# A change to a kernel

A Trainium2 kernel in raw Bass for eight cores. Each change is traced through the code before it is run; then its result is given, and at the end why.

## The inputs

From the reference program:

~~~python
D_MODEL = 1024
BATCH = 16
SEQ = 2048
DEPTH = 2
A_GROUPS = 8
A_GROUP_DIM = D_MODEL // 16
A_DIM = A_GROUPS * A_GROUP_DIM
B_GROUPS = 8
B_GROUP_DIM = D_MODEL // 16
B_DIM = B_GROUPS * B_GROUP_DIM
MIX_DIM = A_DIM + B_DIM
IN_EVEN = 2 * A_DIM + 3 * B_DIM
A_CONV_WIDTH = 31
B_CONV_WIDTH = 3
CHUNK = 128
C_GROUPS = 8
C_GROUP_DIM = D_MODEL // 8
C_DIM = C_GROUPS * C_GROUP_DIM
D_FF = 4 * D_MODEL
N_EVEN = (DEPTH + 1) // 2
N_ODD = DEPTH // 2
RMS_EPS = 1e-6
LN_EPS = 1e-5
kernel_name = "hybrid_conformer_shortconv_gmlp_trunk"
def setup_inputs(seed: int = 0) -> dict:
    key = jax.random.key(seed)
    ks = iter(jax.random.split(key, 32))
    def nrm(shape, scale):
        return jax.random.normal(next(ks), shape, jnp.float32) * scale
    def gain(shape):
        return 1.0 + nrm(shape, 0.02)
    d = D_MODEL
    return {
        "x": nrm((BATCH, SEQ, d), 1.0),
        "ev_norm_g": gain((N_EVEN, d)),
        "ev_w_in": nrm((N_EVEN, d, IN_EVEN), d ** -0.5),
        "ev_conv_a_w": nrm((N_EVEN, A_CONV_WIDTH, A_DIM), A_CONV_WIDTH ** -0.5),
        "ev_conv_a_b": nrm((N_EVEN, A_DIM), 0.02),
        "ev_ln_a_g": gain((N_EVEN, A_DIM)),
        "ev_ln_a_b": nrm((N_EVEN, A_DIM), 0.02),
        "ev_conv_b_w": nrm((N_EVEN, B_CONV_WIDTH, B_DIM), B_CONV_WIDTH ** -0.5),
        "ev_w_out": nrm((N_EVEN, MIX_DIM, d), MIX_DIM ** -0.5),
        "od_norm_g": gain((N_ODD, d)),
        "od_w_in": nrm((N_ODD, d, 2 * C_DIM), d ** -0.5),
        "od_b_in": nrm((N_ODD, 2 * C_DIM), 0.02),
        "od_ln_v_g": gain((N_ODD, C_DIM)),
        "od_ln_v_b": nrm((N_ODD, C_DIM), 0.02),
        "od_w_s": nrm((N_ODD, C_GROUPS, CHUNK, CHUNK), CHUNK ** -0.5),
        "od_b_s": gain((N_ODD, C_GROUPS, CHUNK)),
        "od_w_out": nrm((N_ODD, C_DIM, d), C_DIM ** -0.5),
        "mlp_norm_g": gain((DEPTH, d)),
        "mlp_w1": nrm((DEPTH, d, D_FF), d ** -0.5),
        "mlp_w2": nrm((DEPTH, D_FF, d), D_FF ** -0.5),
        "final_norm_g": gain((d,)),
    }
~~~

## The kernel

This version passes the check below. Parts that the changes do not touch are left out, as marked.

~~~python
import contextlib
from collections import namedtuple
import numpy as np
import concourse.bass as bass
import concourse.mybir as mybir
from concourse.bass_utils import run_bass_kernel_spmd
F32 = mybir.dt.float32
BF16 = mybir.dt.bfloat16
AF = mybir.ActivationFunctionType
ALU = mybir.AluOpType
NCORES = 8
TOK = 4096
T = 1024
NTB = 8
NSLOT = 5
N_MT = 4
RMS_EPS = 1e-6
LN_EPS = 1e-5
SM_G = 0
SM_CB = 40
SM_BU = 52
SM_LNGV = 60
SM_LNBV = 68
SM_CAB = 76
SM_LNG = 92
SM_LNB = 108
SM_N = 124
class Signal:
    def __init__(self, sem, step, known):
        self.sem, self.step, self.known = sem, step, known
        self.n = 0
        self.at = {}
        self.seen = {}
    def done(self, key):
        self.n += self.step
        self.at[key] = self.n
        return self.step
    def __getitem__(self, key):
        return self.known.get(key, 1)
    def last(self, keys):
        return max(keys, key=lambda k: self[k])
    def news(self, who, key):
        if self.seen.get(who, 0) >= self[key]:
            return False
        self.seen[who] = self[key]
        return True
Step = namedtuple("Step", "do key bank piece buf col", defaults=(None, None, None, None))
UNIQUE = ([("ev_in", c) for c in range(5)] + [("ev_out", d) for d in range(2)]
# ... lines 49 to 52 left out
def mlp_pieces(L):
    r = []
    for fq in range(4):
        r += [("w1", L, 2 * fq), ("w1", L, 2 * fq + 1), ("w2", L, fq, 0), ("w2", L, fq, 1)]
    return r
def all_pieces():
    r = list(IN0)
    for mt in range(N_MT):
        r += [("ev_out", d) for d in range(2)] + mlp_pieces(0)
        r += [("od_in", c) for c in (2, 3, 0, 1)] + [("od_out", d) for d in range(2)]
        if mt + 1 < N_MT:
            r += IN0
        r += mlp_pieces(1)
    return r
PIECES = all_pieces()
def fin_in_place(mt, hf, c):
    return (mt, hf) == (N_MT - 1, 0) and c >= 4
class Order:
    def __init__(self):
        self.steps = []
        self.turn = 0
        self.held = set()
        self.used = 0
        self.loaded = 0
        self.slot = {}
        self.n_sig = 0
        self.n_r = 0
        self.whole()
    def add(self, do, *key, **f):
        self.steps.append(Step(do, (do,) + key, **f))
    def bank(self):
        while True:
            b = self.turn % 8
            self.turn += 1
            if b not in self.held:
                return b
    def take(self, n):
        self.used += n
        return list(range(self.used - n, self.used))
    def load(self, slot, old):
        i = self.loaded
        if i < len(PIECES):
            self.loaded += 1
            self.slot[i] = slot
            self.add("w_in", i, piece=i, buf=slot, col=old)
    def release(self, i):
        self.load(self.slot[i], i)
    def sq(self, n, mt, hf, pr):
        self.add("sq", n, mt, hf, pr)
    def acc(self, n, mt, hf, pr):
        self.add("acc", n, mt, hf, pr)
    def sums(self, n, mt, hf):
        self.add("ss", n, mt, hf, bank=self.bank())
    def rows(self, n, mt, hf, cs=range(8)):
        for c in cs:
            self.add("xw", n, mt, hf, c)
    def fin(self, mt, hf):
        for c in range(8):
            self.add("fin", mt, hf, c, buf=c // 2)
    def squares(self, n, mt, hf, pr):
        self.sq(n, mt, hf, pr)
        if n == 4:
            for c in (2 * pr, 2 * pr + 1):
                if not fin_in_place(mt, hf, c):
                    self.add("yg", mt, hf, c)
# ... lines 118 to 177 left out
        mt = N_MT - 1
# ... lines 179 to 205 left out
    def gated(self, do, mt, m, hf, ps, pv):
        bs = self.bank()
        bv = self.bank()
        self.add(do, mt, m, hf, bank=(bs, bv), piece=(ps, pv), buf=self.n_sig % 2)
        self.n_sig += 1
# ... lines 211 to 214 left out
        for hf in range(2):
# ... lines 216 to 228 left out
    def free_gates(self):
        for p in self.gates:
            self.release(p)
    def free_in(self):
        for p in (self.pc, self.pbv, self.pbg):
            self.release(p)
    def b_gates(self, mt, m):
        self.add("c_halo", mt, m)
        for hf in range(2):
            self.gated("cv", mt, m, hf, self.pc, self.pbv)
        self.add("c_halo_out", mt, m)
    def b_in(self, mt, m):
        self.b_gates(mt, m)
        self.add("taps", mt, m)
    def b_out(self, mt, m):
        for hf in range(2):
            self.add("bg", mt, m, hf, bank=self.bank(), piece=self.pbg)
    def b_branch(self, mt, m):
        self.b_in(mt, m)
        self.b_out(mt, m)
    def conv(self, mt, m, pr):
        self.add("conv", mt, m, pr, bank=self.bank(), buf=m if mt == 0 else 0)
    def load_cw(self, mt, m):
        self.add("cw_in", mt, m, buf=m if mt == 0 else 0)
    def ln_sums(self, mt):
        b = self.bank()
        self.add("ln_mm", mt, bank=b)
        self.add("ln_var", mt, bank=b)
    def norm_silu(self, mt, m):
        self.add("ln_norm", mt, m)
        self.silu(mt, m)
    def silu(self, mt, m):
        for i in range(4):
            self.add("silu", mt, 4 * m + i)
    def out(self, mt, first):
        p2 = self.take(2)
# ... lines 265 to 270 left out
        for hf in range(2):
# ... lines 272 to 276 left out
                n += 1
                self.summed(1, mt, hf, d)
                for go in first.get(n, ()):
                    go()
                if hf == 1 and d % 4 == 3:
                    self.release(p2[d // 4])
    def alone(self, mt):
        self.glu(mt, {1: [lambda: self.sq(0, 0, 1, 0), lambda: self.sq(0, 0, 1, 1), lambda: self.acc(0, 0, 1, 1)],
                      2: [lambda: self.sq(0, 0, 1, 2), lambda: self.acc(0, 0, 1, 2), lambda: self.sq(0, 0, 1, 3), lambda: self.acc(0, 0, 1, 3)],
                      3: [lambda: self.sums(0, 0, 1), lambda: self.rows(0, 0, 1)]})
        def conv(m):
            self.conv(mt, m, 0)
            self.conv(mt, m, 1)
        conv(0)
        self.free_gates()
        conv(1)
        self.b_gates(mt, 0)
        self.add("taps", mt, 0)
        conv(2)
        conv(3)
        self.b_gates(mt, 1)
        self.ln_sums(mt)
        self.norm_silu(mt, 0)
        self.add("taps", mt, 1)
        self.b_out(mt, 0)
        self.quadrants(mt, 0)
        self.add("ln_norm", mt, 1)
        self.b_gates(mt, 2)
        self.silu(mt, 1)
        self.b_out(mt, 1)
        self.add("ln_norm", mt, 2)
        self.quadrants(mt, 1)
        self.add("taps", mt, 2)
        self.b_gates(mt, 3)
        self.add("ln_norm", mt, 3)
        self.silu(mt, 2)
        self.quadrants(mt, 2)
        self.silu(mt, 3)
        self.b_out(mt, 2)
        self.add("taps", mt, 3)
        self.b_out(mt, 3)
        self.quadrants(mt, 3)
        self.free_in()
    def quadrants(self, mt, m):
        for g in range(4 * m, 4 * m + 4):
            self.add("to_mixT", mt, g)
    def ahead(self, mt):
        self.glu(mt, {1: [lambda: self.acc(3, mt - 1, 1, 3)], 4: [lambda: self.sums(3, mt - 1, 1)]})
        self.free_gates()
        self.load_cw(mt, 0)
        for m in range(4):
            self.b_branch(mt, m)
        self.free_in()
    def behind(self, mt, side):
        def at(k, fn, *a, **f):
            side.setdefault(k, []).append(lambda: fn(*a, **f))
        for m in range(4):
            fq, t0 = m // 2, (2, 14)[m % 2]
            at((fq, 1, t0), self.conv, mt, m, 0)
            at((fq, 1, t0 + 2), self.conv, mt, m, 1)
            if m < 3:
                at((fq, 1, t0 + 2), self.load_cw, mt, m + 1)
        at((2, 0, 6), self.ln_sums, mt)
        for m in range(4):
            at((2, 0, 9 + 2 * m), self.add, "ln_norm", mt, m)
        for g in range(16):
            at((2, 1, 1 + g), self.add, "silu", mt, g)
        at((2, 1, 16), self.add, "to_mix", mt)
        for m in range(4):
# ... lines 346 to 351 left out
        def u():
            c, hf = uq.pop(0)
            self.add("u", mt, c, hf, bank=self.bank(), piece=up[c // 4])
            if hf == 1 and c % 4 == 3:
                self.release(up[c // 4])
        def sp(tb):
            self.add("sp", mt, tb, bank=(self.bank(), self.bank()), buf=tb % 3)
        def y(tb):
            self.add("y", mt, tb, buf=tb % 3)
# ... lines 361 to 387 left out
        for hf in range(2):
# ... lines 389 to 422 left out
        for mt in range(N_MT):
# ... lines 424 to 426 left out
            def at(k, fn, *a):
                side.setdefault(k, []).append(lambda: fn(*a))
# ... lines 429 to 456 left out
ORDER = Order().steps
def build_program(known=None):
# ... lines 459 to 461 left out
    dram = lambda n, s, k="ExternalInput", dt=F32: nc.dram_tensor(n, s, dt, kind=k).ap()
# ... lines 463 to 469 left out
    with contextlib.ExitStack() as es:
        sb = lambda name, shape, dt=F32: es.enter_context(nc.sbuf_tensor(name, shape, dt))
# ... lines 472 to 487 left out
        ARENA = 97536
        arena = sb("arena", [128, ARENA // 4])
        banks = [es.enter_context(nc.psum_tensor(f"bank{i}", [128, 512], F32)) for i in range(8)]
        def place(off, n, dt=F32):
            nb = n * (2 if dt == BF16 else 4)
            assert off % 4 == 0 and nb % 4 == 0 and off + nb <= ARENA, (off, nb)
            ap = arena[:, off // 4:(off + nb) // 4]
            return ap.bitcast(BF16) if dt == BF16 else ap
        xnT = cols_f[:].bitcast(BF16).rearrange("p (m t) -> p m t", m=8)
        CW, XO, MO, AO = 38912, 48128, 56576, 72960
        hid = [place(16384 * i, 8 * T, BF16).rearrange("p (m t) -> p m t", m=8) for i in range(2)]
        rbuf = [place(32768 + 2048 * i, 512) for i in range(3)]
        cw = [ap.rearrange("p (i q n) -> p i q n", i=4, q=9)
              for ap in (place(CW, 4608, BF16), place(20512, 4608, BF16), cols_f[:, 0:2304].bitcast(BF16), place(MO, 4608, BF16))]
        cc = [place(4096 * i, 1024).rearrange("p (s n) -> p s n", s=4) for i in range(2)]
        sig = [place(8192 + 2048 * i, 512) for i in range(2)]
        cgP = [place(12288 + 4112 * i, 1028).rearrange("p (s n) -> p s n", s=4) for i in range(2)]
        X = place(XO, 16 * 264, BF16).rearrange("p (g n) -> p g n", g=16)
        sgate = place(XO, 4096, BF16).rearrange("p (i m n) -> p i m n", i=4, m=4)
        mixT = place(MO, 8192, BF16).rearrange("p (m t) -> p m t", m=8)
        aP = place(AO, 4096, BF16).rearrange("p (m s n) -> p m s n", m=4, s=4)
        a_conv = place(AO, 4096).rearrange("p (g n) -> p g n", g=16)
        a_alt = [ap.rearrange("p (g n) -> p g n", g=4) for ap in (cols_f[:, 2304:3328], place(34336, 1024))]
        mixA = place(AO, 4096, BF16).rearrange("p (s m n) -> p s m n", s=4, m=4)
        sqb = [[acc[:, i, :].rearrange("p (b n) -> p b n", b=2) for i in range(2)],
               [sqt[i][:, 1, :].rearrange("p (b n) -> p b n", b=2) for i in range(2)]]
        part = sqt[0][:, 0, :]
        ln_alone = [rs[:, 0, 0:256], rs[:, 0, 256:512], rs[:, 1, 0:256]]
        ln_beside = [place(93440 + 1024 * i, 256) for i in range(3)]
        rsm = place(77056, 1024).rearrange("p (f t) -> p f t", f=2)
        xs = [cols_f[:].rearrange("p (c t) -> p c t", c=8), place(0, 8 * 512).rearrange("p (c t) -> p c t", c=8)]
        tsum = sqt[1][:, 0, :].rearrange("p (g n) -> p g n", g=2)
        xn0 = place(81152, 8 * T, BF16).rearrange("p (m t) -> p m t", m=8)
        obuf = [place(81152 + 4096 * i, 1024).rearrange("p (c t) -> p c t", c=2) for i in range(4)]
        zq = cols_f[:].rearrange("p (z r c n) -> p z r c n", z=2, r=4, c=2)
        stage = place(CW, 8 * 512).rearrange("p (c t) -> p c t", c=8)
        uT = place(0, 8 * T, BF16).rearrange("p (m t) -> p m t", m=8)
        yT = place(16384, 8 * T, BF16).rearrange("p (m t) -> p m t", m=8)
        vhat = place(32768, 8 * 1024, BF16).rearrange("p (b c) -> p b c", b=8)
        svb = [place(49152 + 4096 * i, 1024).rearrange("p (g t) -> p g t", g=8) for i in range(3)]
        vbuf = [place(61440 + 4096 * i, 1024) for i in range(2)]
        vtmp = [place(69632 + 2048 * i, 512) for i in range(2)]
        b_v = place(73728, 1024)
        ws_f = place(MO, 1024).rearrange("p (g t) -> p g t", g=8)
        bs_bc = place(MO + 4096, 1024).rearrange("p (g t) -> p g t", g=8)
        ws_t = place(MO + 8192, 512).rearrange("p (g t) -> p g t", g=4)
        ws_n = place(MO + 10240, 1024, BF16)
        ones_f = place(MO + 12288, 128)
        signals = {}
        def signal(name, step=1):
            signals[name] = Signal(es.enter_context(nc.semaphore(name)), step, known.get(name, {}))
            return signals[name]
# ... lines 540 to 547 left out
        laida = signal("laida")
        silus = signal("silus")
        ygained = signal("ygained")
        scaled = signal("scaled")
# ... lines 552 to 563 left out
        gated = signal("gated")
        laid = signal("laid")
        suma = signal("suma")
        lned = signal("lned")
        vsum = signal("vsum")
        vstat = signal("vstat")
        sved = signal("sved")
        ended = signal("ended")
        blked = signal("blked")
        biased = signal("biased")
        summedp = signal("summedp")
        haloed = signal("haloed")
        centred = signal("centred")
        sumq = signal("sumq")
        ys = signal("ys")
        ready = signal("ready")
        vroot = signal("vroot")
        x_in = [[signal(f"x_in{i}_{p}", 16) for p in range(4)] for i in range(2)]
        st_in = signal("st_in", 16)
        w_in = [signal(f"w_in{i}", 16) for i in range(NSLOT)]
        wq_in = [[signal(f"wq_in{i}_{m}", 16) for m in range(4)] for i in range(2)]
        cw_in = [signal(f"cw_in{i}", 16) for i in range(4)]
        x_at = [signal(f"x_at{i}", 16) for i in range(2)]
        mix_at = signal("mix_at", 16)
        sm_in = signal("sm_in", 16)
        ws_in = signal("ws_in", 16)
        bs_in = signal("bs_in", 16)
        ws_out = signal("ws_out", 16)
        wsT_in = signal("wsT_in", 16)
        bv_in = signal("bv_in", 16)
        xs_in = [signal(f"xs_in{i}", 16) for i in range(2)]
        y_out = [signal(f"y_out{i}", 16) for i in range(4)]
        def a_rows(mt, g, n=1):
            return a_alt[g // 4 - 2][:, g % 4:g % 4 + n, :] if mt == 0 and g >= 8 else a_conv[:, g:g + n, :]
        def ln_rows(mt):
            return ln_beside if mt else ln_alone
        def factors(n, hf):
            return rsm[:, hf, :] if n == 1 else rs[:, hf, :]
        def cols(hf):
            return slice(hf * 512, (hf + 1) * 512)
        def h_done(n, mt, hf, pr):
            d = 2 * pr + 1
            return (("out", mt, hf, d), ("w2", 0, mt, 3, hf, d), ("od", mt, hf, d), ("w2", 1, mt, 3, hf, d))[n - 1]
        def quarter(qt):
            return slice(qt * 256, (qt + 1) * 256)
        def half_cols(ap, hf):
            return ap.rearrange("p s (b n) -> p s b n", n=32)[:, :, 4 * hf:4 * hf + 4, :]
        def by_phase(ap):
            return ap.rearrange("p (b s n) -> p s b n", b=4, s=4)
        def tensor_program(pe):
            held = {}
            last = {}
            def claim(b):
                if b in held:
                    sig_, k = held[b]
                    if sig_.news("pe", k):
                        pe.wait_ge(sig_.sem, sig_[k])
            def weights(i, k, m=None):
                last[i] = k
                if i < 2:
                    if wq_in[i][m].news("pe", i):
                        pe.wait_ge(wq_in[i][m].sem, wq_in[i][m][i])
                elif w_in[slot_of[i]].news("pe", i):
                    pe.wait_ge(w_in[slot_of[i]].sem, w_in[slot_of[i]][i])
                return ring[slot_of[i]]
            def columns_normed(n, mt, hf, c):
                if n in (1, 3):
                    if scaled.news("pe", ("xg", n, mt, hf, c)):
                        pe.wait_ge(scaled.sem, scaled["xg", n, mt, hf, c])
                elif normed.news("pe", ("xw", n, mt, hf, c)):
                    pe.wait_ge(normed.sem, normed["xw", n, mt, hf, c])
            def by_feature(i, k, m, b, src, hf, kcs=range(8), start=True, stop=True, n=None, mt=None, at=None, into=slice(None)):
                w = weights(i, k, m).rearrange("p (m k n) -> p m k n", m=4, k=8)
                if start:
                    claim(b)
                for kc in kcs:
                    if n is not None:
                        columns_normed(n, mt, hf, kc)
                    r = pe.matmul(banks[b][:, into], lhsT=w[:, m, kc, :], rhs=src[:, kc, at or cols(hf)],
                                  start=start and kc == kcs[0], stop=stop and kc == kcs[-1])
                r.then_inc(filled.sem, filled.done(k))
            for s in ORDER:
# ... lines 646 to 661 left out
                elif do == "w2":
                    _, L, mt, fq, hf, d = k
                    hk = hidden.last([("w1", L, mt, fq, hf, c) for c in range(8)])
                    if hidden.news("pe", hk):
                        pe.wait_ge(hidden.sem, hidden[hk])
                    by_feature(s.piece, k, d % 4, b, hid[fq % 2], hf)
                    held[b] = (hsum, k)
                elif do == "w2q":
                    _, qt, d = k
                    hk = hidden.last([("w1", 1, N_MT - 1, 3, 1, c) for c in range(8)])
                    if hidden.news("pe", hk):
                        pe.wait_ge(hidden.sem, hidden[hk])
# ... lines 674 to 718 left out
                            r = pe.matmul(banks[b[hb]][:, j * 128:(j + 1) * 128], lhsT=vhat[:, tb, g * 128:(g + 1) * 128],
                                          rhs=wsT_bf[:, g, :], start=True, stop=True)
                        r.then_inc(filled.sem, filled.done(k + (hb,)))
                        held[b[hb]] = (sved, k + (hb,))
                elif do == "od":
                    _, mt, hf, d = k
                    yk = ys.last([("y", mt, tb) for tb in range(4 * hf, 4 * hf + 4)])
                    if ys.news("pe", yk):
                        pe.wait_ge(ys.sem, ys[yk])
                    by_feature(s.piece, k, d % 4, b, yT, hf)
                    held[b] = (hsum, k)
                elif do in ("out_b", "out"):
                    _, mt, hf, d = k
                    if do == "out_b" or s.buf == "all":
                        gk = gated.last([("bg", mt, m, hf) for m in range(4)])
                        if gated.news("pe", gk):
                            pe.wait_ge(gated.sem, gated[gk])
                    if do == "out":
                        if mt:
                            lk = laid.last([("reorder", mt, m, h_) for m in range(4) for h_ in range(hf + 1)])
                            if laid.news("pe", lk):
                                pe.wait_ge(laid.sem, laid[lk])
                        else:
                            lk = ("to_mixT", 0, 15)
                            if laid.news("pe", lk):
                                pe.wait_ge(laid.sem, laid[lk])
                            if laida.news("pe", ("to_mixT", 0, 15)):
                                pe.wait_ge(laida.sem, laida["to_mixT", 0, 15])
                    kcs = range(4, 8) if do == "out_b" else range(8) if s.buf == "all" else range(4)
                    by_feature(s.piece, k, d % 4, b, mixT, hf, kcs, s.buf != "rest", s.buf != "open")
                    held[b] = (hsum, k)
                elif do == "conv":
                    _, mt, m, pr = k
                    if haloed.news("pe", ("x_halo", mt)):
                        pe.wait_ge(haloed.sem, haloed["x_halo", mt])
                    if mt == 0:
                        if pr == 0:
                            pe.wait_ge(xlaid.sem, xlaid["to_X", mt, m])
                            pe.wait_ge(xlaida.sem, xlaida["to_X", mt, m])
                    elif x_at[m // 2].news("pe", ("to_x", mt, m // 2)):
                        pe.wait_ge(x_at[m // 2].sem, x_at[m // 2]["to_x", mt, m // 2])
                    if cw_in[s.buf].news("pe", ("cw_in", mt, m)):
                        pe.wait_ge(cw_in[s.buf].sem, cw_in[s.buf]["cw_in", mt, m])
                    claim(b)
                    for gi in range(2):
                        i = pr * 2 + gi
                        for q in range(9):
# ... lines 766 to 778 left out
                elif do == "spatial_b":
# ... lines 780 to 785 left out
                    held[b] = (biased, k + ("t",))
            for i, k in last.items():
                filled.at["piece", i] = filled.at[k]
        def scalar_program(act):
# ... lines 790 to 793 left out
            for s in ORDER:
                do, k, b = s.do, s.key, s.bank
                if do == "sq":
# ... lines 797 to 810 left out
                    else:
# ... lines 812 to 816 left out
                        sq_into[pr % 2] = (summedp if n == 0 and mt > 0 else summed, ("acc", n, mt, hf, pr))
                    part_ = src[:, 2 * pr:2 * pr + 2, :] if src is stage else src[:, 2 * pr:2 * pr + 2, cols(hf)]
                    act.activation(out=dst, in_=part_, func=AF.Square).then_inc(squared.sem, squared.done(k))
                elif do == "ss":
# ... lines 821 to 834 left out
                    if n == 1 and hf == 0:
                        if mt:
                            act.wait_ge(laid.sem, laid["reorder", mt, 3, 1])
                    f = factors(n, hf)
                    act.wait_ge(filled.sem, filled[k])
# ... lines 840 to 863 left out
                elif do == "yg":
                    _, mt, hf, c = k
                    act.wait_ge(squared.sem, squared["sq", 4, mt, hf, c // 2])
                    act.activation(out=h[:, c, cols(hf)], in_=h[:, c, cols(hf)], func=AF.Copy,
                                   scale=sm[:, SM_G + 32 + c:SM_G + 33 + c]).then_inc(ygained.sem, ygained.done(k))
                elif do == "xg":
# ... lines 870 to 872 left out
                    act.wait_ge(hsum.sem, hsum[("out" if n == 1 else "od"), mt, hf, c])
                    act.activation(out=xnT[:, c, cols(hf)], in_=h[:, c, cols(hf)], func=AF.Copy,
                                   scale=sm[:, SM_G + 8 * n + c:SM_G + 8 * n + c + 1]).then_inc(scaled.sem, scaled.done(k))
                elif do in ("glu", "cv"):
# ... lines 877 to 909 left out
                elif do == "ln_var":
# ... lines 911 to 914 left out
                    act.activation(out=ln_v, in_=ln_v, func=AF.Exp, scale=-0.5).then_inc(lnroot.sem, lnroot.done(k))
                elif do == "silu":
                    _, mt, g = k
                    if lned.news("act", ("ln_norm", mt, g // 4)):
                        act.wait_ge(lned.sem, lned["ln_norm", mt, g // 4])
                    if g == 0:
                        act.wait_ge(haloed.sem, haloed["x_halo_out", mt])
                    act.activation(out=sgate[:, g % 4, g // 4, :], in_=a_rows(mt, g)[:, 0, :], func=AF.Silu, bias=sm[:, SM_LNB + g:SM_LNB + g + 1],
                                   scale=sm[:, SM_LNG + g:SM_LNG + g + 1]).then_inc(silus.sem, silus.done(k))
                elif do == "w1":
                    _, L, mt, fq, hf, c = k
                    if fq == 0 and hf == 0 and c == 0:
                        mk = mt if L == 0 else mt + 1
                        if mk < N_MT:
                            act.wait_ge(gated.sem, gated["bg", mk, 3, 1])
                            act.wait_ge(haloed.sem, haloed["c_halo_out", mk, 3])
                    act.wait_ge(relus.sem, relus[k])
                    act.activation(out=hid[fq % 2][:, c, cols(hf)], in_=rbuf[s.buf], func=AF.Square).then_inc(hidden.sem, hidden.done(k))
                elif do == "to_mixT":
                    _, mt, g = k
                    if silus.news("act", ("silu", mt, 4 * (g // 4) + 3)):
                        act.wait_ge(silus.sem, silus["silu", mt, 4 * (g // 4) + 3])
                    i, m = g % 4, g // 4
                    for q in (2, 3):
                        act.activation(out=mixT[32 * i:32 * i + 32, m, :].rearrange("p (b s n) -> p b s n", b=8, s=4)[:, :, q, :],
                                       in_=sgate[32 * q:32 * q + 32, i, m, :].rearrange("p (b n) -> p b n", b=8),
                                       func=AF.Copy).then_inc(laida.sem, laida.done(k))
                elif do == "v":
                    _, mt, tb, d = k
                    act.wait_ge(vsum.sem, vsum[k])
                    if tb >= 2 and d == 0:
                        act.wait_ge(vhats.sem, vhats["v_hat", mt, tb - 2])
                    if mt == 0 and tb == 0 and d == 0:
                        act.wait_ge(ws_out.sem, ws_out["ws"])
                    act.activation(out=vbuf[tb % 2][:, d * 512:(d + 1) * 512], in_=vtmp[d], func=AF.Gelu,
                                   accum_out=st[:, s.col + d:s.col + d + 1]).then_inc(geluv.sem, geluv.done(k))
                elif do == "v_sq":
                    _, mt, tb = k
                    c = s.col
                    act.wait_ge(geluv.sem, geluv["v", mt, tb, 1])
                    if tb == 0 and mt:
                        act.wait_ge(mix_at.sem, mix_at["to_mix", mt])
                    elif tb == 0:
                        act.wait_ge(laid.sem, laid[("to_mixT", 0, 15)])
                        act.wait_ge(laida.sem, laida["to_mixT", mt, 15])
                    act.activation(out=vhat[:, tb, :], in_=vbuf[tb % 2], func=AF.Square, scale=1.0 / 32,
                                   accum_out=st[:, c + 2:c + 3]).then_inc(vsq.sem, vsq.done(k))
                elif do == "v_hat":
                    _, mt, tb = k
                    c = s.col
                    act.wait_ge(vstat.sem, vstat["v_stat", mt, tb, 6])
                    act.wait_ge(vsq.sem, vsq["v_sq", mt, tb])
                    act.activation(out=vhat[:, tb, :], in_=vbuf[tb % 2], func=AF.Identity, bias=st[:, c + 6:c + 7],
                                   scale=st[:, c + 5:c + 6]).then_inc(vhats.sem, vhats.done(k))
                elif do == "u":
                    _, mt, c, hf = k
                    act.wait_ge(filled.sem, filled[k])
                    act.activation(out=uT[:, c, cols(hf)], in_=banks[b][:], func=AF.Gelu,
                                   bias=sm[:, SM_BU + c:SM_BU + c + 1], scale=1.0).then_inc(gelus.sem, gelus.done(k))
        def vector_program(dve):
            relu_keys = []
            for s in ORDER:
                do, k, b = s.do, s.key, s.bank
                if do == "consts":
                    dve.memset(mean1[:], 1.0 / 1024).then_inc(blked.sem, blked.done("mean1"))
                    dve.memset(eps[:], RMS_EPS).then_inc(blked.sem, blked.done("eps"))
                    dve.memset(blk[:], 0.0).then_inc(blked.sem, blked.done("zero"))
# ... lines 982 to 996 left out
                elif do == "xw":
# ... lines 998 to 1003 left out
                    if rooted.news("dve", ("ss", n, mt, hf)):
                        dve.wait_ge(rooted.sem, rooted["ss", n, mt, hf])
                    src = stage[:, c, :] if n == 0 and mt > 0 else h[:, c, cols(hf)]
                    dst = xn0 if n == 0 else xnT
                    dve.scalar_tensor_tensor(out=dst[:, c, cols(hf)], in0=src, scalar=sm[:, SM_G + 8 * n + c:SM_G + 8 * n + c + 1],
                                             in1=factors(n, hf), op0=ALU.mult, op1=ALU.mult).then_inc(normed.sem, normed.done(k))
                elif do == "w1":
# ... lines 1011 to 1020 left out
                elif do in ("out", "out_b", "w2", "od"):
# ... lines 1022 to 1030 left out
                    else:
# ... lines 1032 to 1035 left out
                        if mt:
                            if xs_in[hf].news("dve", ("xs_in", mt, hf)):
                                dve.wait_ge(xs_in[hf].sem, xs_in[hf]["xs_in", mt, hf])
                            dve.wait_ge(ended.sem, ended["fin", mt - 1, hf, d])
                            dve.tensor_tensor(out=h[:, d, cols(hf)], in0=banks[b][:], in1=xs[hf][:, d, :],
                                              op=ALU.add).then_inc(hsum.sem, hsum.done(k))
                            continue
                    if before is not None and hsum.news("dve", before):
                        dve.wait_ge(hsum.sem, hsum[before])
                    dve.tensor_tensor(out=h[:, d, cols(hf)], in0=banks[b][:], in1=h[:, d, cols(hf)],
                                      op=ALU.add).then_inc(hsum.sem, hsum.done(k))
                elif do == "glu":
                    _, mt, m, hf = k
                    dve.wait_ge(filled.sem, filled[k])
                    dve.wait_ge(gate.sem, gate[k])
                    dve.tensor_tensor(out=half_cols(aP[:, m], hf), in0=by_phase(banks[b[1]][:]), in1=by_phase(sig[s.buf]),
                                      op=ALU.mult).then_inc(glued.sem, glued.done(k))
                elif do == "cv":
# ... lines 1054 to 1056 left out
                    if m >= 2 and hf == 0:
                        dve.wait_ge(haloed.sem, haloed["c_halo_out", mt, m - 2])
                        dve.wait_ge(tapped.sem, tapped["taps", mt, m - 2, 4])
                    dve.tensor_tensor(out=half_cols(cgP[m % 2][:, :, 1:257], hf), in0=by_phase(banks[b[1]][:]), in1=by_phase(sig[s.buf]),
                                      op=ALU.mult).then_inc(glued.sem, glued.done(k))
                elif do == "taps":
# ... lines 1063 to 1065 left out
                    dve.wait_ge(glued.sem, glued["cv", mt, m, 1])
                    dve.wait_ge(haloed.sem, haloed["c_halo", mt, m])
                    if m >= 2:
                        dve.wait_ge(gated.sem, gated["bg", mt, m - 2, 1])
                    dve.tensor_scalar(out=o3, in0=cg[:, :, 1:257], scalar1=wc(2), scalar2=None,
                                      op0=ALU.mult).then_inc(tapped.sem, tapped.done(k + (0,)))
                    for n, (so, si, cs, t) in enumerate(((slice(1, 4), slice(0, 3), slice(1, 257), 1), (slice(0, 1), slice(3, 4), slice(0, 256), 1),
                                                         (slice(2, 4), slice(0, 2), slice(1, 257), 0), (slice(0, 2), slice(2, 4), slice(0, 256), 0))):
                        dve.wait_ge(tapped.sem, tapped[k + (n,)])
                        dve.scalar_tensor_tensor(out=o3[:, so, :], in0=cg[:, si, cs], scalar=wc(t), in1=o3[:, so, :],
                                                 op0=ALU.mult, op1=ALU.add).then_inc(tapped.sem, tapped.done(k + (n + 1,)))
                elif do == "bg":
                    _, mt, m, hf = k
                    dve.wait_ge(filled.sem, filled[k])
                    if tapped.news("dve", ("taps", mt, m, 4)):
                        dve.wait_ge(tapped.sem, tapped["taps", mt, m, 4])
                    dve.tensor_tensor(out=by_phase(mixT[:, 4 + m, cols(hf)]), in0=by_phase(banks[b][:]),
                                      in1=half_cols(cc[m % 2], hf), op=ALU.mult).then_inc(gated.sem, gated.done(k))
                elif do == "to_mixT":
                    _, mt, g = k
                    if silus.news("dve", ("silu", mt, 4 * (g // 4) + 3)):
                        dve.wait_ge(silus.sem, silus["silu", mt, 4 * (g // 4) + 3])
                    i, m = g % 4, g // 4
                    for q in (0, 1):
                        dve.tensor_copy(out=mixT[32 * i:32 * i + 32, m, :].rearrange("p (b s n) -> p b s n", b=8, s=4)[:, :, q, :],
                                        in_=sgate[32 * q:32 * q + 32, i, m, :].rearrange("p (b n) -> p b n", b=8)).then_inc(laid.sem, laid.done(k))
                elif do == "to_X":
                    _, mt, m = k
                    dve.wait_ge(glued.sem, glued["glu", mt, m, 1])
                    for i in range(4):
                        for q in range(3):
                            dve.tensor_copy(out=X[32 * q:32 * q + 32, 4 * m + i, 8:264],
                                            in_=aP[32 * i:32 * i + 32, m, q, :]).then_inc(xlaid.sem, xlaid.done(k))
                elif do == "reorder":
                    _, mt, m, hf = k
                    if m == 0 and hf == 0:
                        dve.wait_ge(mix_at.sem, mix_at["to_mix", mt])
                    dve.tensor_copy(out=by_phase(mixT[:, m, cols(hf)]),
                                    in_=half_cols(mixA[:, :, m], hf)).then_inc(laid.sem, laid.done(k))
                elif do == "conv" and k[3] == 1:
                    _, mt, m, pr = k
                    dve.wait_ge(conved.sem, conved[k])
                    if m:
                        dve.wait_ge(suma.sem, suma["conv", mt, m - 1, 1])
                    dve.tensor_tensor(out=tsum, in0=a_rows(mt, 4 * m, 2), in1=a_rows(mt, 4 * m + 2, 2),
                                      op=ALU.add).then_inc(suma.sem, suma.done(k + ("t",)))
                    dve.wait_ge(suma.sem, suma[k + ("t",)])
                    if m:
                        dve.tensor_tensor(out=tsum[:, 0, :], in0=tsum[:, 0, :], in1=tsum[:, 1, :],
                                          op=ALU.add).then_inc(suma.sem, suma.done(k + ("u",)))
# ... lines 1116 to 1118 left out
                elif do == "ln_var":
# ... lines 1120 to 1126 left out
                    dve.scalar_tensor_tensor(out=ln_v, in0=banks[b][:, 256:512], scalar=LN_EPS, in1=ln_m2,
                                             op0=ALU.add, op1=ALU.subtract).then_inc(lned.sem, lned.done(k))
                elif do == "ln_norm":
                    _, mt, m = k
                    a = a_rows(mt, 4 * m, 4)
# ... lines 1132 to 1179 left out
                elif do == "sp":
# ... lines 1181 to 1183 left out
                    if tb == 0:
                        if mt:
                            dve.wait_ge(mix_at.sem, mix_at["to_mix", mt])
                        else:
                            dve.wait_ge(laida.sem, laida["to_mixT", mt, 15])
                    if tb >= 3:
                        dve.wait_ge(ys.sem, ys["y", mt, tb - 3])
# ... lines 1191 to 1222 left out
                elif do == "fin" and fin_in_place(*k[1:]):
# ... lines 1224 to 1226 left out
                    if hsum.news("dve", ("w2", 1, mt, 3, hf, c)):
                        dve.wait_ge(hsum.sem, hsum["w2", 1, mt, 3, hf, c])
                    dve.scalar_tensor_tensor(out=h[:, c, cols(hf)], in0=h[:, c, cols(hf)], scalar=sm[:, SM_G + 32 + c:SM_G + 33 + c],
                                             in1=rs[:, hf, :], op0=ALU.mult, op1=ALU.mult).then_inc(finished.sem, finished.done(k))
        def pool_program(pool):
            for s in ORDER:
# ... lines 1233 to 1257 left out
                            pool.wait_ge(filled.sem, filled["sp", mt - 1, 7, 1])
# ... lines 1259 to 1278 left out
                            pool.wait_ge(filled.sem, filled["sp", mt - 1, 7, 1])
# ... lines 1280 to 1328 left out
                elif do == "fin" and not fin_in_place(*k[1:]):
                    _, mt, hf, c = k
                    if hf == 0 and c == 0 and mt + 1 < N_MT:
                        pool.wait_ge(silus.sem, silus["silu", mt + 1, 15])
                    if c % 2 == 0 and (hf or mt):
                        before = ("fin", mt, 0, c + 1) if hf else ("fin", mt - 1, 1, c + 1)
# ... lines 1335 to 1337 left out
                    if ygained.news("pool", ("yg", mt, hf, c)):
                        pool.wait_ge(ygained.sem, ygained["yg", mt, hf, c])
                    pool.tensor_tensor(out=obuf[s.buf][:, c % 2, :], in0=h[:, c, cols(hf)], in1=rs[:, hf, :],
                                       op=ALU.mult).then_inc(ended.sem, ended.done(k))
                elif do == "v_stat":
# ... lines 1343 to 1347 left out
                elif do == "y":
                    _, mt, tb = k
                    uk = gelus.last([("u", mt, c, tb // 4) for c in range(8)])
                    if gelus.news("pool", uk):
                        pool.wait_ge(gelus.sem, gelus[uk])
                    for hb in range(2):
                        pool.wait_ge(sved.sem, sved["sp", mt, tb, hb])
                        pool.tensor_tensor(out=yT[:, hb * 4:hb * 4 + 4, tb * 128:(tb + 1) * 128], in0=svb[s.buf][:, hb * 4:hb * 4 + 4, :],
                                           in1=uT[:, hb * 4:hb * 4 + 4, tb * 128:(tb + 1) * 128], op=ALU.mult).then_inc(ys.sem, ys.done(k))
        def sync_program(sp):
            for s in ORDER:
                do, k, b = s.do, s.key, s.bank
                if do == "x_in":
                    _, mt, hf, pr = k
                    sp.dma_start(out=h[:, 2 * pr:2 * pr + 2, cols(hf)], in_=x[mt, hf, :, 2 * pr:2 * pr + 2, :]).then_inc(x_in[hf][pr].sem, x_in[hf][pr].done(k))
                elif do == "sm_in":
                    sp.dma_start(out=sm[:], in_=smallp).then_inc(sm_in.sem, sm_in.done("sm"))
                elif do == "spatial_in":
                    sp.wait_ge(filled.sem, filled["out", 0, 1, 7])
                    sp.dma_start(out=ws_f, in_=bigc[:, 1024:2048].rearrange("p (g t) -> p g t", g=8)).then_inc(ws_in.sem, ws_in.done("ws"))
                    sp.dma_start(out=bs_bc, in_=bigc[:, 2048:3072].rearrange("p (g t) -> p g t", g=8)).then_inc(bs_in.sem, bs_in.done("bs"))
                elif do == "spatial_w":
                    sp.wait_ge(ready.sem, ready["ws_n"])
                    sp.dma_start(out=ws_scr, in_=ws_n).then_inc(ws_out.sem, ws_out.done("ws"))
                    sp.wait_ge(ws_out.sem, ws_out["ws"])
                    for q in range(4):
                        sp.dma_start(out=wsT_bf[32 * q:32 * q + 32].rearrange("p g t -> p (g t)"),
                                     in_=ws_scr.rearrange("(n s) f -> s n f", s=4)[q]).then_inc(wsT_in.sem, wsT_in.done("wsT"))
                elif do == "to_x":
                    _, mt, pr = k
                    if pr == 0:
                        sp.wait_ge(filled.sem, filled["sp", mt - 1, 7, 1])
                        sp.wait_ge(ys.sem, ys["y", mt - 1, 7])
                        sp.wait_ge(normed.sem, normed["xw", 0, mt, 1, 7])
                    sp.wait_ge(glued.sem, glued["glu", mt, 2 * pr + 1, 1])
                    for n in range(16):
                        i, q = n // 4, n % 4
                        sp.dma_start(out=X[32 * q:32 * q + 32].rearrange("p (m i) n -> p m i n", i=4)[:, 2 * pr:2 * pr + 2, i, 8:264],
                                     in_=aP[32 * i:32 * i + 32, 2 * pr:2 * pr + 2, q, :]).then_inc(x_at[pr].sem, x_at[pr].done(k))
                elif do == "to_mix":
                    mt = k[1]
                    sp.wait_ge(silus.sem, silus["silu", mt, 15])
                    for n in range(16):
                        sp.dma_start(out=mixA[32 * (n // 4):32 * (n // 4) + 32, n % 4],
                                     in_=sgate[32 * (n % 4):32 * (n % 4) + 32, n // 4]).then_inc(mix_at.sem, mix_at.done(k))
                elif do == "stage_in":
                    _, mt, hf = k
                    if hf == 0:
                        sp.wait_ge(filled.sem, filled["conv", mt - 1, 3, 1])
                        sp.wait_ge(haloed.sem, haloed["x_halo_out", mt - 1])
                        if mt == 1:
                            sp.wait_ge(laid.sem, laid[("to_mixT", 0, 15)])
                            sp.wait_ge(laida.sem, laida["to_mixT", 0, 15])
                        else:
                            sp.wait_ge(mix_at.sem, mix_at["to_mix", mt - 1])
                    else:
                        sp.wait_ge(normed.sem, normed["xw", 0, mt, 0, 7])
                    sp.dma_start(out=stage, in_=x[mt, hf]).then_inc(st_in.sem, st_in.done(k))
                elif do == "bv_in":
                    mt = k[1]
                    sp.wait_ge(relus.sem, relus["w1", 0, mt, 3, 1, 7])
                    sp.dma_start(out=b_v, in_=bigc[:, 0:1024]).then_inc(bv_in.sem, bv_in.done(k))
                elif do == "xs_in":
                    _, mt, hf = k
                    if hf == 0:
                        sp.wait_ge(filled.sem, filled["w1", 1, mt - 1, 3, 1, 7])
                    else:
                        sp.wait_ge(filled.sem, filled["w2", 1, mt - 1, 2, 1, 7])
                    sp.dma_start(out=xs[hf], in_=x[mt, hf]).then_inc(xs_in[hf].sem, xs_in[hf].done(k))
                elif do == "fin" and k[3] % 2 == 1:
                    _, mt, hf, c = k
                    if not fin_in_place(mt, hf, c):
                        sp.wait_ge(ended.sem, ended[k])
                        src = obuf[s.buf]
                    else:
                        sp.wait_ge(finished.sem, finished[k])
                        src = h[:, c - 1:c + 1, cols(hf)]
                    sp.dma_start(out=y[mt, hf, :, c - 1:c + 1, :], in_=src).then_inc(y_out[s.buf].sem, y_out[s.buf].done(k))
                elif do == "zfin" and k[2] % 2 == 1:
# ... lines 1427 to 1441 left out
def _pos():
    p = np.arange(128)
    return 4 * (p % 32) + p // 32
def _pack_inputs(inp):
    pc = lambda v, n: np.asarray(v, np.float32).reshape(n, 128).T
    qc = lambda v: np.tile(np.asarray(v, np.float32).reshape(16, 32).T, (4, 1))
# ... lines 1448 to 1489 left out
_CACHE = {}
def _prog():
    if "nc" not in _CACHE:
        _CACHE["nc"] = build_program()[0]
    return _CACHE["nc"]
# ... lines 1495 to 1508 left out
~~~

## The check

Each version is built for the chip and then run in the instruction-level simulator with its race detector on. The run must end, and the outputs must be finite and agree with the reference within bounds. A version can fail by a data race, a semaphore race, a deadlock, NaN or inf, wrong values, a read of memory that it has not written, or a refusal by the build. The simulator fills memory that was never written with NaN and refuses most reads of bytes that still belong to an earlier tile.

## Change 1, to the kernel above

~~~diff
--- before.py
+++ after.py
@@ -297,25 +297,26 @@
         self.b_gates(mt, 1)
         self.ln_sums(mt)
         self.norm_silu(mt, 0)
+        self.add("to_mix0", mt, 0)
         self.add("taps", mt, 1)
         self.b_out(mt, 0)
-        self.quadrants(mt, 0)
-        self.add("ln_norm", mt, 1)
+        self.norm_silu(mt, 1)
+        self.add("to_mix0", mt, 1)
         self.b_gates(mt, 2)
-        self.silu(mt, 1)
         self.b_out(mt, 1)
-        self.add("ln_norm", mt, 2)
-        self.quadrants(mt, 1)
+        self.norm_silu(mt, 2)
+        self.quadrants(mt, 2)
         self.add("taps", mt, 2)
         self.b_gates(mt, 3)
-        self.add("ln_norm", mt, 3)
-        self.silu(mt, 2)
-        self.quadrants(mt, 2)
-        self.silu(mt, 3)
+        self.norm_silu(mt, 3)
+        self.quadrants(mt, 3)
         self.b_out(mt, 2)
+        for hf in range(2):
+            self.add("reorder0", mt, 0, hf)
         self.add("taps", mt, 3)
         self.b_out(mt, 3)
-        self.quadrants(mt, 3)
+        for hf in range(2):
+            self.add("reorder0", mt, 1, hf)
         self.free_in()
     def quadrants(self, mt, m):
         for g in range(4 * m, 4 * m + 4):
@@ -509,6 +510,7 @@
         a_conv = place(AO, 4096).rearrange("p (g n) -> p g n", g=16)
         a_alt = [ap.rearrange("p (g n) -> p g n", g=4) for ap in (cols_f[:, 2304:3328], place(34336, 1024))]
         mixA = place(AO, 4096, BF16).rearrange("p (s m n) -> p s m n", s=4, m=4)
+        mixA0 = place(20512, 2048, BF16).rearrange("p (m s n) -> p m s n", m=2, s=4)
         sqb = [[acc[:, i, :].rearrange("p (b n) -> p b n", b=2) for i in range(2)],
                [sqt[i][:, 1, :].rearrange("p (b n) -> p b n", b=2) for i in range(2)]]
         part = sqt[0][:, 0, :]
@@ -585,6 +587,7 @@
         cw_in = [signal(f"cw_in{i}", 16) for i in range(4)]
         x_at = [signal(f"x_at{i}", 16) for i in range(2)]
         mix_at = signal("mix_at", 16)
+        mix0_at = [signal(f"mix0_at{i}", 16) for i in range(2)]
         sm_in = signal("sm_in", 16)
         ws_in = signal("ws_in", 16)
         bs_in = signal("bs_in", 16)
@@ -739,7 +742,7 @@
                             if laid.news("pe", lk):
                                 pe.wait_ge(laid.sem, laid[lk])
                         else:
-                            lk = ("to_mixT", 0, 15)
+                            lk = laid.last([("to_mixT", 0, 15), ("reorder0", 0, 1, 1)])
                             if laid.news("pe", lk):
                                 pe.wait_ge(laid.sem, laid[lk])
                             if laida.news("pe", ("to_mixT", 0, 15)):
@@ -935,7 +938,7 @@
                     if silus.news("act", ("silu", mt, 4 * (g // 4) + 3)):
                         act.wait_ge(silus.sem, silus["silu", mt, 4 * (g // 4) + 3])
                     i, m = g % 4, g // 4
-                    for q in (2, 3):
+                    for q in (1, 2, 3):
                         act.activation(out=mixT[32 * i:32 * i + 32, m, :].rearrange("p (b s n) -> p b s n", b=8, s=4)[:, :, q, :],
                                        in_=sgate[32 * q:32 * q + 32, i, m, :].rearrange("p (b n) -> p b n", b=8),
                                        func=AF.Copy).then_inc(laida.sem, laida.done(k))
@@ -955,7 +958,7 @@
                     if tb == 0 and mt:
                         act.wait_ge(mix_at.sem, mix_at["to_mix", mt])
                     elif tb == 0:
-                        act.wait_ge(laid.sem, laid[("to_mixT", 0, 15)])
+                        act.wait_ge(laid.sem, laid[laid.last([("to_mixT", 0, 15), ("reorder0", 0, 1, 1)])])
                         act.wait_ge(laida.sem, laida["to_mixT", mt, 15])
                     act.activation(out=vhat[:, tb, :], in_=vbuf[tb % 2], func=AF.Square, scale=1.0 / 32,
                                    accum_out=st[:, c + 2:c + 3]).then_inc(vsq.sem, vsq.done(k))
@@ -1086,9 +1089,15 @@
                     if silus.news("dve", ("silu", mt, 4 * (g // 4) + 3)):
                         dve.wait_ge(silus.sem, silus["silu", mt, 4 * (g // 4) + 3])
                     i, m = g % 4, g // 4
-                    for q in (0, 1):
+                    for q in (0,):
                         dve.tensor_copy(out=mixT[32 * i:32 * i + 32, m, :].rearrange("p (b s n) -> p b s n", b=8, s=4)[:, :, q, :],
                                         in_=sgate[32 * q:32 * q + 32, i, m, :].rearrange("p (b n) -> p b n", b=8)).then_inc(laid.sem, laid.done(k))
+                elif do == "reorder0":
+                    _, mt, m, hf = k
+                    if hf == 0:
+                        dve.wait_ge(mix0_at[m].sem, mix0_at[m]["to_mix0", mt, m])
+                    dve.tensor_copy(out=by_phase(mixT[:, m, cols(hf)]),
+                                    in_=half_cols(mixA0[:, m], hf)).then_inc(laid.sem, laid.done(k))
                 elif do == "to_X":
                     _, mt, m = k
                     dve.wait_ge(glued.sem, glued["glu", mt, m, 1])
@@ -1384,6 +1393,12 @@
                         i, q = n // 4, n % 4
                         sp.dma_start(out=X[32 * q:32 * q + 32].rearrange("p (m i) n -> p m i n", i=4)[:, 2 * pr:2 * pr + 2, i, 8:264],
                                      in_=aP[32 * i:32 * i + 32, 2 * pr:2 * pr + 2, q, :]).then_inc(x_at[pr].sem, x_at[pr].done(k))
+                elif do == "to_mix0":
+                    _, mt, m = k
+                    sp.wait_ge(silus.sem, silus["silu", mt, 4 * m + 3])
+                    for n in range(16):
+                        sp.dma_start(out=mixA0[32 * (n // 4):32 * (n // 4) + 32, m, n % 4],
+                                     in_=sgate[32 * (n % 4):32 * (n % 4) + 32, n // 4, m]).then_inc(mix0_at[m].sem, mix0_at[m].done(k))
                 elif do == "to_mix":
                     mt = k[1]
                     sp.wait_ge(silus.sem, silus["silu", mt, 15])
@@ -1396,7 +1411,7 @@
                         sp.wait_ge(filled.sem, filled["conv", mt - 1, 3, 1])
                         sp.wait_ge(haloed.sem, haloed["x_halo_out", mt - 1])
                         if mt == 1:
-                            sp.wait_ge(laid.sem, laid[("to_mixT", 0, 15)])
+                            sp.wait_ge(laid.sem, laid[laid.last([("to_mixT", 0, 15), ("reorder0", 0, 1, 1)])])
                             sp.wait_ge(laida.sem, laida["to_mixT", 0, 15])
                         else:
                             sp.wait_ge(mix_at.sem, mix_at["to_mix", mt - 1])
~~~

### Trace

1. Hunks in order.
 - `alone`: adds `to_mix0` steps for m=0 and 1, keeps `quadrants` for m=2 and 3 only, adds `reorder0` for m=0 and 1, and moves `ln_norm`/`silu`.
 - `mixA0`: new view, arena byte 20512, 2048 bf16 elements.
 - `mix0_at`: two semaphores, step 16.
 - PE `out`: mt=0 waits for the later of two `laid` keys.
 - ACT `to_mixT`: copies q=1,2,3 instead of 2,3, counting on `laida`.
 - ACT `v_sq`: same `laid.last`.
 - DVE `to_mixT`: q=0 only; DVE `reorder0` is new, `mixA0` to `mixT`.
 - SP `to_mix0`: 16 DMAs per m, `sgate` to `mixA0`.
 - SP `stage_in` at mt=1: same `laid.last`.

2. Shape and space of `mixA0`. `place(20512, 2048, BF16)` takes 4096 bytes, 20512 to 24608, inside 97536, with 20512 a multiple of 4. `m=2, s=4` leaves n=256. The range starts where `cgP` ends: 12288 + 2×4112 = 20512. It lies inside `cw[1]` (20512 to 29728) and inside `hid[1]` (16384 to 32768). No other printed arena view live during `alone` touches it; `cc`, `sig` and `cgP` all stop by 20512, and `a_alt[1]` starts at 34336.

3. Is `cw[1]` still being read when the DMA writes over it? `load_cw` uses `buf=m if mt == 0 else 0`, so `cw[1]` serves conv(0,1) only. SP waits `silus["silu", mt, 4 * m + 3]`; ACT's silu waits `lned["ln_norm", ...]`, and `ln_norm` follows `ln_sums`, which the order places after conv(3). DVE also waits `conved[k]` for every conv pair, each of which follows its matmuls. Matmuls complete in program order, by the Trainium skill's TensorE page. The PE also waited on `cw_in[1]` before reading, so the old load is ordered too.

4. Does `hid[1]` get written before `reorder0` has read `mixA0`? First write: ACT `w1` with fq=1, L=0, mt=0, after `relus[k]`. The relu is a DVE step far behind the last `reorder0` in DVE order, and its input comes from matmuls after `out`, whose PE wait includes `laid["reorder0",0,1,1]`. That wait closes the question.

5. Address mapping. For m=0, n=0: `mixA0[0:32,0,0] <- sgate[0:32,0,0]`. n=6: `mixA0[32:64,0,2] <- sgate[64:96,1,0]`. n=15: `mixA0[96:128,0,3] <- sgate[96:128,3,0]`. So partition block i, phase q receives block q, index i, matching the removed copies, which wrote `mixT[32i..]` phase q from `sgate[32q.., i, m]`. Each side is [32, 256] bf16. The existing `to_mix` uses the identical n//4, n%4 mapping into `mixA`.

6. Does `reorder0` put columns in the right order? It writes `by_phase(mixT[:, m, cols(hf)])` from `half_cols(mixA0[:, m], hf)`. `mixA0[:, m]` is [p, s, 256], as `mixA[:, :, m]` is in `reorder`. The same helper pair in `glu` splits bank columns into `aP` phases, so `reorder0` is its inverse, as `reorder` is for mt≥1. For hf=0 it takes b 0..3, for hf=1 b 4..7; both halves are issued. `mixT` m=0,1 are filled whole.

7. Coverage of m=2,3. For g=8..15, DVE does q=0 and ACT q=1,2,3: four quadrants, none twice. ACT q=1 reads partitions 32..63, a 32-partition start of the same kind as 64 and 96. ACT waits `silus` up to 4*(g//4)+3 first, and so does DVE. The two engines write disjoint 32-column pieces.

8. Counts. DVE increments `laid` once per g, eight times, then four times for `reorder0`: ("to_mixT",0,15) is 8 and ("reorder0",0,1,1) is 12. `laid.last` compares the known values, so it selects the latter in the final build; with values defaulting to 1 it only affects which wait is emitted, not an increment. `laida` gets 3 per g, ending at 24, and its key for g=15 holds that total. Keys for g<8 have vanished; every printed wait names g=15 for mt=0.

9. Semaphore race on `mix0_at`? Sixteen DMAs add 16 each, so `mix0_at[m]` reaches 256 once, and the recorded key is the final 256. Each m has its own semaphore. DVE waits the full total on hf=0, and hf=1 follows on the same engine. The DMA page's warning concerns intermediate values standing for one of several transfers; here only the full sum is awaited. `x_at` has the same 16×16 form.

10. `sgate` now has an extra reader, the DMA. Which later writers overlap it (48128 to 56320)?
 - Later silus for m=2,3 write `sgate[:, i, m, :]`, 512-byte pieces distinct from m=0,1.
 - `stage` (38912 to 55296): SP waits `laid` at 12, after DVE saw both `mix0_at` totals, plus `laida`.
 - `vhat` (32768 to 49152) reaches `sgate` i=0, m=0,1: ACT's `v_sq` waits `laid` at 12.
 - `svb` from 49152: written by DVE, which itself waited `mix0_at`, and waits `laida` at tb=0.
 All four are ordered behind the DMA reads.

11. `mixT` m=0,1 (56576 to 60672) overlaps `cw[3]` (56576 to 65792). Conv(0,3) precedes `ln_sums`, and DVE reached `ln_norm` after it. The PE reads `mixT` only after `laid` 12 and `laida` 24, with `gated` covering the B half.

12. Can the new order deadlock? DVE: ln_norm 0, taps 1, bg 0, ln_norm 1, cv 2, bg 1, ln_norm 2, to_mixT 8..11, taps 2, cv 3, ln_norm 3, to_mixT 12..15, bg 2, reorder0 0, taps 3, bg 3, reorder0 1. ACT: silu 0..3, silu 4..7, cv 2, silu 8..11, its to_mixT, cv 3, silu 12..15, its to_mixT. Every wait named looks back: taps 2 needs bg 0, taps 3 needs bg 1, cv 3 needs taps 1 and c_halo_out 1, to_mixT needs its own silus. SP's `to_mix0` waits a silu step placed before it. Bank allocation keeps its order: gates 2, bg 1, gates 3, bg 2, bg 3.

13. Buffers touched by the reordering: `cc[m % 2]` for taps 2 is rewritten after bg 0, by `gated["bg", mt, m - 2, 1]`; `cgP` for cv 3 waits `tapped["taps", mt, m - 2, 4]`. Those guards moved with nothing removed. ACT's hidden half of `cv` is unchanged by the diff, and pool and SP code is partly left out; nothing rests on it here.

14. Weighing. No printed access is left unordered, the mapping agrees with the removed copies, and the counts close. The riskiest access is the DMA read of `sgate` against the `vhat` and `stage` writes; the moved `laid.last([... ("reorder0", 0, 1, 1)])` waits close it. The forecast is a pass, with slight doubt for unseen waits.

Verdict before the run: it passes the check (chance of passing: 90 in 100).

### Result

The version passed the check.

## Why change 1 passed

A near version failed with a semaphore race:

~~~text
SemaphoreRace: DVE (I-17966) waits for semaphore $170 mix0_at >= 256, which can be met by SP (I-24337) (incremented it to 16), SP (I-24338) (incremented it to 32), SP (I-24339) (incremented it to 48), SP (I-24340) (incremented it to 64), SP (I-24341) (incremented it to 80), SP (I-24342) (incremented it to 96), SP (I-24343) (incremented it to 112), SP (I-24344) (incremented it to 128), SP (I-24345) (incremented it to 144), SP (I-24346) (incremented it to 160), SP (I-24347) (incremented it to 176), SP (I-24348) (incremented it to 192), SP (I-24349) (incremented it to 208), SP (I-24350) (incremented it to 224), SP (I-24351) (incremented it to 240), SP (I-24352) (incremented it to 256) and also  [cut]
~~~

From that version to this one:

~~~diff
--- before.py
+++ after.py
@@ -588,5 +588,5 @@
         x_at = [signal(f"x_at{i}", 16) for i in range(2)]
         mix_at = signal("mix_at", 16)
-        mix0_at = signal("mix0_at", 16)
+        mix0_at = [signal(f"mix0_at{i}", 16) for i in range(2)]
         sm_in = signal("sm_in", 16)
         ws_in = signal("ws_in", 16)
@@ -1096,5 +1096,5 @@
                     _, mt, m, hf = k
                     if hf == 0:
-                        dve.wait_ge(mix0_at.sem, mix0_at["to_mix0", mt, m])
+                        dve.wait_ge(mix0_at[m].sem, mix0_at[m]["to_mix0", mt, m])
                     dve.tensor_copy(out=by_phase(mixT[:, m, cols(hf)]),
                                     in_=half_cols(mixA0[:, m], hf)).then_inc(laid.sem, laid.done(k))
@@ -1399,5 +1399,5 @@
                     for n in range(16):
                         sp.dma_start(out=mixA0[32 * (n // 4):32 * (n // 4) + 32, m, n % 4],
-                                     in_=sgate[32 * (n % 4):32 * (n % 4) + 32, n // 4, m]).then_inc(mix0_at.sem, mix0_at.done(k))
+                                     in_=sgate[32 * (n % 4):32 * (n % 4) + 32, n // 4, m]).then_inc(mix0_at[m].sem, mix0_at[m].done(k))
                 elif do == "to_mix":
                     mt = k[1]
~~~

The likeliest break was the handoff from SP's DMAs to DVE's `reorder0`. For each m, SP issues 16 DMAs that each add 16, so one m is worth 256. The near version counted both m on one `mix0_at`. SP issues the m=1 group after `silus["silu", mt, 4 * m + 3]`, without waiting for DVE's m=0 wait, so 32 DMAs adding up to 512 could be in flight together.

The near run's message says DVE's wait for `>= 256` can be met by SP increments from 16 to 256 "and also" others. It is cut there; the others are likely the m=1 group. A sum of 256 then does not show that all 16 m=0 DMAs landed. The Trainium skill's page on DMA gives the same rule: two DMAs in flight on one semaphore can fill each other's count, so each in-flight slot needs its own.

Here `mix0_at[m].sem` gives each m its own count, which reaches 256 only when that m's 16 DMAs have all finished.

The other new exposure is early reuse of `sgate` and `mixA0`. At mt=0 the `out` matmuls, and the `stage_in` and `v_sq` writers, wait on `laid.last([("to_mixT", 0, 15), ("reorder0", 0, 1, 1)])`. That is 8 for the copies plus 4 for the reorders, so 12.

The trace in hindsight. The forecast was right. Step 9 decided it: a separate semaphore per m, 16×16 = 256, and a wait for the full sum. Steps 8 and 10 closed reuse with `laid` at 12 and `laida` at 24; both recount correctly.

Step 3 is false where it says "DVE also waits `conved[k]` for every conv pair": the printed branch is `do == "conv" and k[3] == 1`, so only pair 1 of each m. The PE's program order still covers pair 0.

Step 10 is false where it says "All four are ordered behind the DMA reads": the later silus for m=2 and 3 wait for no `mix0_at`, and they are safe only because they write other bytes of `sgate`. Its list also leaves out `X`, which starts at the same `XO`; the next write of it by `to_x` waits for `filled["sp", mt - 1, 7, 1]`, whose matmuls read `vhat`, first written behind `laid` at 12.

Step 4 leans on DVE `w1` lines that are left out. The pass settles, for the simulator, step 14's doubt about unseen waits; a chip was not run.

To carry over. When a change splits one DMA transfer into groups that can be in flight together, check that each group waited for separately has its own semaphore and that the consumer waits for that group's full sum, here 16 DMAs of 16 each.
